# A change to a kernel

A Trainium2 kernel in Tile for eight cores. Each change is traced through the code before it is run; then its result is given, and at the end why.

## The inputs

From the reference program:

~~~python
D_MODEL = 1024
BATCH = 1
SEQ = 1024
DEPTH = 2
D_MIX = D_MODEL
N_MIXERS = 4
D_GROUP = D_MIX // N_MIXERS
MLA_HEADS = 4
MLA_Q_RANK = D_MODEL // 4
MLA_KV_RANK = D_MODEL // 8
MLA_NOPE = 64
MLA_ROPE = 32
MLA_V = D_GROUP // MLA_HEADS
ROPE_THETA = 10000.0
CONV_WIDTH = 3
CONV_CH = D_GROUP
POOL_WINDOWS = (2, 4, 8, 16)
POOL_GROUPS = len(POOL_WINDOWS)
POOL_CH = D_GROUP // POOL_GROUPS
SWA_HEADS = 4
SWA_KV_HEADS = 2
SWA_HEAD_DIM = D_GROUP // SWA_HEADS
SWA_WINDOW = 128
BLOCK = 128
D_FF = -(-8 * D_MODEL // (3 * 256)) * 256
RMS_EPS = 1e-6
IN_SPLITS = (MLA_Q_RANK, MLA_KV_RANK, MLA_ROPE,
             CONV_CH, CONV_CH, CONV_CH,
             D_GROUP,
             SWA_HEADS * SWA_HEAD_DIM,
             SWA_KV_HEADS * SWA_HEAD_DIM,
             SWA_KV_HEADS * SWA_HEAD_DIM)
D_IN = sum(IN_SPLITS)
kernel_name = "hybrid_parallel_mla_conv_pool_swa"
_drawn_inputs = setup_float32
def setup_float32(seed: int = 0) -> dict:
    key = jax.random.key(0)
    ks = jax.random.split(key, 17)
    f32 = jnp.float32
    def dense(k, shape, fan_in):
        return jax.random.normal(k, shape, f32) * fan_in ** -0.5
    def gain(k, shape):
        return 1.0 + 0.05 * jax.random.normal(k, shape, f32)
    return {
        "x": jax.random.normal(ks[0], (BATCH, SEQ, D_MODEL), f32),
        "attn_norm": gain(ks[1], (DEPTH, D_MODEL)),
        "w_in": dense(ks[2], (DEPTH, D_MODEL, D_IN), D_MODEL),
        "mla_q_norm": gain(ks[3], (DEPTH, MLA_Q_RANK)),
        "w_uq": dense(ks[4], (DEPTH, MLA_Q_RANK, MLA_HEADS * (MLA_NOPE + MLA_ROPE)), MLA_Q_RANK),
        "mla_kv_norm": gain(ks[5], (DEPTH, MLA_KV_RANK)),
        "w_ukv": dense(ks[6], (DEPTH, MLA_KV_RANK, MLA_HEADS * (MLA_NOPE + MLA_V)), MLA_KV_RANK),
        "conv_w": dense(ks[7], (DEPTH, CONV_WIDTH, CONV_CH), CONV_WIDTH),
        "pool_w": dense(ks[8], (DEPTH, POOL_GROUPS, POOL_CH, POOL_CH), POOL_CH),
        "pool_scale": gain(ks[9], (DEPTH, D_GROUP)),
        "swa_sinks": 0.5 * jax.random.normal(ks[10], (DEPTH, SWA_HEADS), f32),
        "mix_norm": gain(ks[11], (DEPTH, D_MIX)),
        "w_o": dense(ks[12], (DEPTH, D_MIX, D_MODEL), D_MIX),
        "ffn_norm": gain(ks[13], (DEPTH, D_MODEL)),
        "w_gate_up": dense(ks[14], (DEPTH, D_MODEL, 2 * D_FF), D_MODEL),
        "w_down": dense(ks[15], (DEPTH, D_FF, D_MODEL), D_FF),
        "final_norm": gain(ks[16], (D_MODEL,)),
    }
def setup_float32(seed=0):
    import zlib
    import numpy as np
    out = dict(_drawn_inputs(seed))
    spreads = {}
    factors = {'mla_q_norm': 2.682}
    for name, (base, spread) in spreads.items():
        noise = np.random.default_rng([zlib.crc32(name.encode()), seed]).standard_normal(out[name].shape)
        drawn = base * np.exp(spread * noise) if base else spread * noise
        out[name] = __import__('jax').numpy.asarray(drawn.astype(out[name].dtype))
    for name, factor in factors.items():
        out[name] = (out[name] * factor).astype(out[name].dtype)
    return out
def setup_inputs():
    return {k: jnp.asarray(v).astype(jnp.bfloat16) for k, v in setup_float32(0).items()}
~~~

## The kernel

This version passes the check below. Parts that the changes do not touch are left out, as marked.

~~~python
import math
from contextlib import ExitStack, contextmanager
import ml_dtypes
import numpy as np
import concourse.bass as bass
import concourse.replica_groups as rg
import concourse.tile as tile
from concourse import mybir
F32 = mybir.dt.float32
BF16 = mybir.dt.bfloat16
ALU = mybir.AluOpType
ACTF = mybir.ActivationFunctionType
AX = mybir.AxisListType
POOL = mybir.EngineType.Pool
ENGINES = [mybir.EngineType.PE, mybir.EngineType.DVE, mybir.EngineType.Activation, mybir.EngineType.Pool, mybir.EngineType.SP]
DEP = mybir.DependencyInfo(mybir.DependencyClass.Sync, mybir.DependencyReason.DATA)
L, S, D, DIN, DFF = 2, 1024, 1024, 1952, 2816
EPS = 1e-6
NEG = -1e30
GROUPS = [list(range(8))]
# ... lines 21 to 26 stand in the diff
    return {
        "x": (None, ("core_a", "core_b", "hbm"), None),
        "w_down": (None, "hbm", None),
    }
def _bf(a):
    return np.ascontiguousarray(np.asarray(a, dtype=np.float32).astype(ml_dtypes.bfloat16))
def _tables():
    inv = 1.0 / (10000.0 ** (np.arange(0, 32, 2, dtype=np.float32) / 32))
    ang = np.arange(S, dtype=np.float32)[:, None] * inv[None, :].astype(np.float32)
    c, s = np.cos(ang), np.sin(ang)
    tokc = np.concatenate([c, c], 1)
    toks = np.concatenate([-s, s], 1)
    tok = np.concatenate([tokc, toks], 1).astype(np.float32).reshape(8, 128, 64)
    ct = np.tile(tokc.T, (4, 1)).reshape(128, 8, 128).transpose(1, 0, 2)
    st = np.tile(toks.T, (4, 1)).reshape(128, 8, 128).transpose(1, 0, 2)
    rot = np.ascontiguousarray(np.concatenate([ct, st], 2), dtype=np.float32)
# ... lines 43 to 51 left out
    for b in range(8):
        ok = (dist >= 0) & (dist < 128) & (b * 128 + k >= 0)
        for h in range(4):
            sl = 2.0 ** (-8.0 * (h + 1) / 4)
            bias[b, :, h] = np.where(ok, -sl * dist, NEG)
    band = np.zeros((8, 128, 2, 4, 128), np.float32)
    t = np.arange(128)[None, :]
    for b in range(8):
        for half in range(2):
            src = (np.arange(128) - (128 if half == 0 else 0))[:, None]
            if half == 0 and b == 0:
                continue
            for g, w in enumerate((2, 4, 8, 16)):
                cnt = np.minimum(b * 128 + t + 1, w)
                m = np.where((src <= t) & (src > t - w), 1.0 / cnt, 0.0)
                band[b, :, half, g] = m - (src == t)
    halo = np.ones((8, 128, 1), np.float32)
    halo[0] = 0.0
    f32t = np.ascontiguousarray(np.concatenate([tok, rot, halo], 2))
    return f32t, _bf(mask), _bf(bias.reshape(8, 128, 1024)), _bf(band.reshape(8, 128, 1024)), _bf(np.eye(128))
def _route(arm, r, me=None):
    base = arm.logical - arm.logical % 8
    src = rg.logical_to_physical_core_id(arm.logical if me is None else base + me, 0)
    dst = rg.logical_to_physical_core_id(base + r, 0)
    to = rg.CoreAddress.from_physical(dst)
    return to.pnc, to.rid, rg.get_dma_mask_from_physical(src, dst)
# ... lines 78 to 81 left out
def kernel(tc: tile.TileContext, ins: dict, outs: list) -> None:
# ... lines 83 to 85 left out
    t_mask = nc.inline_tensor(mask_np, name="t_mask")
# ... lines 87 to 91 left out
    V, A, P, T, SP = nc.vector, nc.scalar, nc.gpsimd, nc.tensor, nc.sync
    w_in, w_o, wgu, wd = ins["w_in"], ins["w_o"], ins["w_gate_up"], ins["w_down"]
    with ExitStack() as es:
        const = es.enter_context(tc.tile_pool(name="const", bufs=1))
        wpool = es.enter_context(tc.tile_pool(name="wpool", bufs=1))
        fpool = es.enter_context(tc.tile_pool(name="fpool", bufs=1))
        act = es.enter_context(tc.tile_pool(name="act", bufs=1))
        act2 = es.enter_context(tc.tile_pool(name="act2", bufs=2))
        small = es.enter_context(tc.tile_pool(name="small", bufs=4))
        ps = es.enter_context(tc.tile_pool(name="ps", bufs=2, space=bass.MemoryType.PSUM))
        es.enter_context(tc.manual_schedule(engines=set(ENGINES)))
        inflight = []
        def bulk(out, in_):
# ... lines 105 to 107 left out
            inflight.append(d.ins.name)
# ... lines 109 to 114 left out
        def load_mix(l, between):
            r = w_in[l].rearrange("(k p) c -> p k c", p=128)
            b = wpool.tile([128, 8, 768], BF16, name="wb")
            c = wpool.tile([128, 8, 768], BF16, name="wc", tag="wc")
            for t, c0, src in ((b, 256, KS), (None, 0, 0), (c, 256, UC), (c, 0, GC), (c, 512, UP), (b, 0, QS), (b, 512, GB)):
                if t is None:
                    between()
                    continue
                for k in (0, 4):
                    bulk(t[:, k:k + 4, c0:c0 + 256], r[:, k:k + 4, src:src + 256])
            return b, c
        def load_wo(l):
            w = wpool.tile([128, 8, D], BF16, name="wo", tag="wc")
# ... lines 128 to 131 left out
        gus, dns = {}, {}
        def load_gu(l, c):
            fts = CHUNKS[c]
# ... lines 135 to 140 left out
            gus[c] = gu
        def load_dn(l, c):
            fts = CHUNKS[c]
            dn = fpool.tile([128, len(fts), D], BF16, name=f"dn{c}")
# ... lines 145 to 147 left out
            dns[c] = dn
        wuq, wukv = [], []
        def load_up(l):
            t = act.tile([128, 2, 384], BF16, name="wuq")
            SP.dma_start(out=t[:], in_=ins["w_uq"][l].rearrange("(k p) c -> p k c", p=128))
            wuq.append(t)
            t = const.tile([128, 512], BF16, name="wukv")
            SP.dma_start(out=t[:], in_=ins["w_ukv"][l])
            wukv.append(t)
        def load_poolw(l, eng):
            for g in range(4):
                lo = (g % 2) * 64
                eng.dma_start(out=poolz[lo:lo + 64, g // 2, lo:lo + 64], in_=ins["pool_w"][l, g])
        x_bf = act.tile([128, D], BF16, name="x_bf", tag="rec0")
        SP.dma_start(out=x_bf[:], in_=ins["x"][0, :, :])
        eye = const.tile([128, 128], BF16, name="eye")
        SP.dma_start(out=eye[:], in_=t_eye[:, :])
# ... lines 165 to 169 left out
        P.dma_start(out=tf[:], in_=t_f32[bass.ds(pid, 1), :, :].rearrange("o p f -> (o p) f"))
        tokC, tokS = tf[:, 0:32], tf[:, 32:64]
# ... lines 172 to 175 left out
        P.dma_start(out=gkv[:], in_=ins["mla_kv_norm"][:, :].partition_broadcast(128))
        P.dma_start(out=gq[:], in_=ins["mla_q_norm"][:, :].partition_broadcast(128))
# ... lines 178 to 181 left out
        P.dma_start(out=rows[0:12, :], in_=ins["conv_w"][:, :, :].rearrange("l w (t c) -> (l w t) c", c=128))
        P.dma_start(out=rows[12:16, :], in_=ins["pool_scale"][:, :].rearrange("l (t c) -> (l t) c", c=128))
        P.dma_start(out=rows[16:32, :], in_=ins["mix_norm"][:, :].rearrange("l (t c) -> (l t) c", c=128))
        maskt = const.tile([128, S], BF16, name="maskt")
        biast = const.tile([128, 4, 256], BF16, name="biast")
        band = const.tile([128, 2, 4, 128], BF16, name="band")
        wb, wc = load_mix(0, lambda: bulk(maskt[:], t_mask[bass.ds(pid, 1), :, :].rearrange("o p f -> (o p) f")))
        bulk(band[:], t_band[bass.ds(pid, 1), :, :].rearrange("o p (s g t) -> (o p) s g t", s=2, g=4))
# ... lines 190 to 194 left out
        fing = const.tile([128, D], BF16, name="fing")
        ones = const.tile([128, 128], BF16, name="ones")
        V.memset(ones[:], 1.0)
        neghalf = const.tile([128, 1], F32, name="neghalf")
        V.memset(neghalf[:], -0.5)
# ... lines 200 to 205 left out
        x = const.tile([128, D], F32, name="x")
        eyef = const.tile([128, 128], F32, name="eyef")
        wqr = const.tile([128, 2, 2, 128], BF16, name="wqr")
        cdiag = const.tile([128, 3, 2, 128], BF16, name="cdiag")
        def prep_qr(l):
            src = wuq[l][:].rearrange("p k (h e) -> p k h e", h=4)
            for k in range(2):
                d0 = wqr[:, k, 0, :].rearrange("p (h e) -> p h e", h=4)
                d1 = wqr[:, k, 1, :].rearrange("p (h e) -> p h e", h=4)
                P.tensor_copy(d0[:], src[:, k, :, 64:96])
                P.tensor_copy(d1[:, :, 0:16], src[:, k, :, 80:96])
                P.tensor_copy(d1[:, :, 16:32], src[:, k, :, 64:80])
        def prep_uk(l):
            pt = ps.tile([128, 2, 128], BF16, name="pt", tag="t")
            for h in range(4):
                b = (h % 2) * 64
                T.transpose(pt[b:b + 64, h // 2, :], wukv[l][:, h * 128:h * 128 + 64], eye[:])
            for h in range(4):
                b = (h % 2) * 64
                A.copy(wukT[b:b + 64, h, :], pt[b:b + 64, h // 2, :])
        def prep_conv(l):
            for w in range(3):
                for i in range(2):
                    c = l * 6 + w * 2 + i
                    P.tensor_scalar(cdiag[:, w, i, :], eye[:], par[:, c:c + 1], None, ALU.mult)
        def rstd_of(ssq, n):
            t = small.tile([128, 1], F32, name="rs_t")
            V.tensor_scalar(t[:], ssq, 1.0 / n, EPS, ALU.mult, ALU.add)
# ... lines 234 to 254 stand in the diff
            A.activation(h[:, 512:1024], src[:, 512:1024], ACTF.Copy, scale=r[:])
            for i in range(2):
                pt = ps.tile([128, 4, 128], BF16, name="pt", tag="t")
                for k in range(4):
                    T.transpose(pt[:, k, :], h[:, i * 512 + k * 128:i * 512 + (k + 1) * 128], eye[:])
                gc = gcol[:, g + i * 4:g + i * 4 + 4].unsqueeze(2).to_broadcast([128, 4, 128])
                V.tensor_tensor(hT[:, i * 4:i * 4 + 4, :], pt[:], gc, ALU.mult)
            return hT
        @contextmanager
        def remote(dst, ring=False):
            with tc.collective(replica_groups=GROUPS, shared_outs=[dst], sems=1, alternate_barrier_sems=ring) as cc:
                yield cc
        def send_to(cc, dst, src, to, eight=False):
            (recv,) = cc.sems
            for arm in tc.SwitchCoreId([POOL], n=128):
                pnc, rid, m = _route(arm, to(arm.logical % 8))
                cc.remote_dma(dst, src, remote_sem=recv, pid=pnc, routing_id=rid, dma_engine_mask=_eight(m) if eight else m)
            cc.wait_inc(recv, 8 if eight else 16, acquire=[dst])
        sc = 1.0 / math.sqrt(96.0)
# ... lines 274 to 281 stand in the diff
                c = 16 + l * 8 + gi * 2 + t
                return par[:, c:c + 1]
            def proj(dst, w, c0):
                for k in range(8):
# ... lines 286 to 295 stand in the diff
                for k in range(8):
                    T.matmul(pcq[:], hT[:, k, :], wa[:, k, 0:256], start=(k == 0), stop=(k == 7))
                mine = act2.tile([128, 384], BF16, name="mine")
# ... lines 299 to 310 stand in the diff
                ssq = small.tile([128, 1], F32, name="ssq")
                A.activation(junk[:], pcq[:], ACTF.Square, accum_out=ssq[:])
                ptc = ps.tile([128, 128], BF16, name="pt", tag="t")
                T.transpose(ptc[:], mine[:, 128:256], eye[:])
                ptk = ps.tile([128, 128], BF16, name="pt", tag="t")
                T.transpose(ptk[:], krn[:].rearrange("p h e -> p (h e)"), eye[:])
                V.tensor_copy(mine[:, 0:128], ptc[:])
                A.copy(mine[:, 256:384], ptk[:])
# ... lines 319 to 328 stand in the diff
                A.copy(par[:], pp[:, 0:32])
                prep_uk(0)
            cqn = act.tile([128, 256], BF16, name="cqn")
            V.scalar_tensor_tensor(cqn[:], pcq[:], rq[:], gq[:, l, :], ALU.mult, ALU.mult)
            if l == 0:
                prep_conv(0)
                P.tensor_copy(eyef[:], eye[:])
                P.tensor_copy(x[:], x_bf[:])
            mine2 = act2.tile([128, HW], BF16, name="mine2")
            st = {}
            def p_kv():
                pv = ps.tile([128, 256], F32, name="pg", tag="g")
                proj(pv[:, 0:128], wb, 256)
                for k in range(8):
                    T.matmul(pv[:, 128:256], hT[:, k, :], wb[:, k, 384:512], start=(k == 0), stop=(k == 7))
                A.copy(mine2[:, 0:256], pv[:])
            def p_two(name, w, c0):
                t = ps.tile([128, 2, 128], F32, name="pg", tag="g")
                proj(t[:, 0, :], w, c0)
                proj(t[:, 1, :], w, c0 + 128)
                st[name] = t
            ucs = act.tile([128, 2, 128], F32, name="ucs")
            zx = act2.tile([128, 2, 130], BF16, name="zx")
            def p_up():
                pup = ps.tile([128, 256], F32, name="pu", tag="g")
                for k in range(8):
                    T.matmul(pup[:], hT[:, k, :], wc[:, k, 512:768], start=(k == 0), stop=(k == 7))
                st["up"] = pup
            def z_make():
                V.tensor_tensor(zx[:, :, 2:130], st["gc"][:], ucs[:], ALU.mult)
                V.tensor_copy(mine2[:, 256:260].rearrange("p (t s) -> p t s", t=2), zx[:, :, 128:130])
            p_kv()
            pt = ps.tile([128, 2, 128], BF16, name="pt", tag="t")
            for k in range(2):
                T.transpose(pt[:, k, :], cqn[:, k * 128:(k + 1) * 128], eye[:])
            cqT = act.tile([128, 2, 128], BF16, name="cqT")
            V.tensor_copy(cqT[:], pt[:])
            if l == 1:
                p_two("uc", wc, 256)
                A.copy(ucs[:], st["uc"][:])
            pqn = ps.tile([128, 2, 128], F32, name="pt", tag="t")
            pqr = ps.tile([128, 2, 128], F32, name="pg", tag="g")
            for h in range(4):
                b = (h % 2) * 64
                for k in range(2):
                    T.matmul(pqn[b:b + 64, h // 2, :], wuq[l][:, k, h * 96:h * 96 + 64], cqT[:, k, :], start=(k == 0), stop=(k == 1))
            for m in range(2):
                for k in range(2):
                    T.matmul(pqr[:, m, :], wqr[:, k, m, :], cqT[:, k, :], start=(k == 0), stop=(k == 1))
            qn = act.tile([128, 2, 128], BF16, name="qn")
            A.copy(qn[:], pqn[:])
            q1 = act.tile([128, 128], F32, name="q1")
            q2 = act.tile([128, 128], F32, name="q2")
            V.tensor_tensor(q1[:], pqr[:, 0, :], cosT, ALU.mult)
            V.tensor_tensor(q2[:], pqr[:, 1, :], sinT, ALU.mult)
            if l == 1:
                p_two("gc", wc, 0)
            pls = [ps.tile([128, 2, 128], F32, name="pl", tag="t"), ps.tile([128, 2, 128], F32, name="pl", tag="t")]
            for h in range(4):
                T.matmul(pls[h // 2][:, h % 2, :], wukT[:, h, :], qn[:, h // 2, :], start=True, stop=True)
            for h in range(4):
                sl = slice(h * 32, (h + 1) * 32)
                V.tensor_tensor(qrz[sl, h, :], q1[sl, :], q2[sl, :], ALU.add)
            qlT = act.tile([128, 4, 128], BF16, name="qlT")
            A.copy(qlT[:, 0:2, :], pls[0][:])
            A.copy(qlT[:, 2:4, :], pls[1][:])
            if l == 1:
                z_make()
            PT = act.tile([128, 8, 4, 128], BF16, name="PT", tag="PT")
            sumA = small.tile([128, 4], F32, name="sumA")
            def scores(h):
                s = ps.tile([128, 1024], F32, name="psb", tag="s")
                for j in range(2):
                    T.matmul(s[:, j * 512:(j + 1) * 512], qlT[:, h, :], every[:, 4 * j:4 * j + 4, 0:128], start=True, stop=False)
                    T.matmul(s[:, j * 512:(j + 1) * 512], qrz[:, h, :], every[:, 4 * j:4 * j + 4, 256:384], start=False, stop=True)
                st["s", h] = s
            def smax(h):
                sm = act2.tile([128, 1024], F32, name="sm", tag="sm")
                mx = small.tile([128, 1], F32, name="mx")
                V.tensor_tensor_reduce(sm[:], st["s", h][:], maskt[:], 1.0, -3e38, ALU.add, ALU.max, mx[:])
                nm = small.tile([128, 1], F32, name="nm")
                V.tensor_scalar(nm[:], mx[:], -sc, None, ALU.mult)
                st["m", h] = sm, nm
            def sexp(h):
                sm, nm = st["m", h]
                pr = act2.tile([128, 1024], BF16, name="pr", tag="pr")
                A.activation(pr[:], sm[:], ACTF.Exp, bias=nm[:], scale=sc, accum_out=sumA[:, h:h + 1])
                st["p", h] = pr
            def ptrans(h):
                pr = st["p", h]
                pt = ps.tile([128, 8, 128], BF16, name="pt", tag="t")
                for j in range(8):
                    T.transpose(pt[:, j, :], pr[:, j * 128:(j + 1) * 128], eye[:])
                st["t", h] = pt
            def pcopy(h):
                V.tensor_copy(PT[:, :, h, :], st["t", h][:])
            def square_ch(y, gi):
                ysq = act2.tile([128, 2, 128], BF16, name="ysq")
                P.tensor_tensor(ysq[:], y[:], y[:], ALU.mult)
                st["q", gi] = y, ysq
            def ssq_ch(gi):
                y, ysq = st["q", gi]
                pss = ps.tile([128, 1], F32, name="pss", tag="t")
                for t in range(2):
                    T.matmul(pss[:], ysq[:, t, :], ones[:, 0:1], start=(t == 0), stop=(t == 1))
                r = rstd_of(pss[:], 256)
                rw = act2.tile([128, 128], F32, name="rw")
                P.tensor_scalar(rw[:], ones[:], r[:], None, ALU.mult)
                st["r", gi] = y, rw
            def scale_ch(gi):
                y, rw = st["r", gi]
                pss = ps.tile([128, 128], F32, name="pss", tag="t")
                T.matmul(pss[:], rw[:], eyef[:], start=True, stop=True)
                ys = act.tile([128, 2, 128], BF16, name=f"ys{gi}")
                for t in range(2):
                    V.scalar_tensor_tensor(ys[:, t, :], y[:, t, :], col(gi, t), pss[:], ALU.mult, ALU.mult)
                st["y", gi] = ys
            def qs_evac():
                pq2 = st["qs"]
                for h in range(4):
                    b, kb = (h % 2) * 64, (h // 2) * 64
                    A.activation(qsz[kb:kb + 64, h, :], pq2[b:b + 64, h // 2, :], ACTF.Copy, scale=0.125)
            def halo_send():
                A.copy(mine2[:, 260:516], st["up"][:])
                send_to(cc, hal[:], mine2[:], lambda r: (r + 1) % 8, eight=True)
# ... lines 454 to 459 left out
            if l == 1:
                p_up()
                wo = load_wo(1)
# ... lines 463 to 470 left out
                pcopy(0)
                p_two("qs", wb, 0)
                sexp(2)
                scores(3)
            else:
# ... lines 476 to 478 left out
                A.copy(ucs[:], st["uc"][:])
                smax(2)
                p_two("gc", wc, 0)
# ... lines 482 to 484 left out
                wo = load_wo(0)
# ... lines 486 to 490 left out
                halo_send()
                pcopy(0)
                scores(3)
            hP = act.tile([128, 8, 128], BF16, name="hP")
            live = ExitStack()
            cc = live.enter_context(remote(hP[:], ring=True))
            smax(3)
            ptrans(1)
            if l == 0:
                p_two("qs", wb, 0)
            qs_evac()
            pcopy(1)
# ... lines 503 to 509 stand in the diff
                T.matmul(sw[:], eye[:], biast[:, 2 * p:2 * p + 2, :], start=True, stop=False)
                for i in range(2):
                    h = 2 * p + i
# ... lines 513 to 525 stand in the diff
                V.tensor_reduce(m4[:, 2 * p:2 * p + 2], sws[p][:], AX.X, ALU.max)
            V.tensor_tensor(m4[:], m4[:], sinkb[:, l, :], ALU.max)
            nm4 = small.tile([128, 4], F32, name="nm4")
# ... lines 529 to 534 stand in the diff
            pm = ps.tile([128, 2, 128], F32, name="pt", tag="t")
            for t in range(2):
                T.matmul(pm[:, t, :], poolz[:, t, :], pb[:, t, :], start=True, stop=True)
            yc = act.tile([128, 2, 128], BF16, name="yc")
            for t in range(2):
                c = 12 + l * 2 + t
                A.activation(yc[:, t, :], pm[:, t, :], ACTF.Copy, scale=par[:, c:c + 1])
            square_ch(yc, 2)
            sp = act.tile([128, 4, 256], BF16, name="sp")
            sm4 = small.tile([128, 4], F32, name="sm4")
            for h in range(4):
                A.activation(sp[:, h, :], sws[h // 2][:, h % 2, :], ACTF.Exp, bias=nm4[:, h:h + 1], accum_out=sm4[:, h:h + 1])
            A.activation(es4[:], es4[:], ACTF.Exp)
            olT = act.tile([128, 4, 128], BF16, name="olT")
            pos = [ps.tile([128, 2, 128], F32, name="psb", tag="s") for _ in range(2)]
            def pv_pair(p):
# ... lines 551 to 573 stand in the diff
            for h in range(4):
                for j in range(2):
                    T.transpose(pt[:, j, h, :], sp[:, h, j * 128:(j + 1) * 128], eye[:])
            spT = act.tile([128, 2, 4, 128], BF16, name="spT")
            ya = act.tile([128, 4, 64], BF16, name="ya")
            V.tensor_tensor(ya[:], pa[:], rcA[:].unsqueeze(2).to_broadcast([128, 4, 64]), ALU.mult)
            V.tensor_copy(spT[:], pt[:])
            ssa = small.tile([128, 1], F32, name="ssa")
            A.activation(junk[:], ya[:].rearrange("p h e -> p (h e)"), ACTF.Square, accum_out=ssa[:])
            V.tensor_tensor(sm4[:], sm4[:], es4[:], ALU.add)
            V.reciprocal(sm4[:], sm4[:])
            ssq_ch(1)
            pta = ps.tile([128, 2, 128], BF16, name="pt", tag="t")
            for t in range(2):
                T.transpose(pta[:, t, :], ya[:].rearrange("p h e -> p (h e)")[:, t * 128:(t + 1) * 128], eye[:])
            yaT = act.tile([128, 2, 128], BF16, name="ys0")
            for t in range(2):
                A.activation(yaT[:, t, :], pta[:, t, :], ACTF.Copy, scale=col(0, t))
            st["y", 0] = yaT
            pd = ps.tile([128, 4, 64], F32, name="pt", tag="t")
            for h in range(4):
                b = (h // 2) * 64
                for j, vv in enumerate((hal, mine2)):
                    T.matmul(pd[:, h, :], spT[:, j, h, :], vv[:, 128 + b:192 + b], start=(j == 0), stop=(j == 1))
            yd = act.tile([128, 4, 64], BF16, name="yd")
            V.tensor_tensor(yd[:], pd[:], sm4[:].unsqueeze(2).to_broadcast([128, 4, 64]), ALU.mult)
            ssd = small.tile([128, 1], F32, name="ssd")
            A.activation(junk[:], yd[:].rearrange("p h e -> p (h e)"), ACTF.Square, accum_out=ssd[:])
            scale_ch(2)
            rd = rstd_of(ssd[:], 256)
# ... lines 604 to 618 stand in the diff
                T.transpose(ptd[:, t, :], ydn[:, t * 128:(t + 1) * 128], eye[:])
            ydT = act.tile([128, 2, 128], BF16, name="ys3")
            for t in range(2):
                A.activation(ydT[:, t, :], ptd[:, t, :], ACTF.Copy, scale=col(3, t))
# ... lines 623 to 638 stand in the diff
                load_up(1)
# ... lines 640 to 674 stand in the diff
                if l == 1:
# ... lines 676 to 685 stand in the diff
                    prep_uk(1)
                    prep_conv(1)
# ... lines 688 to 708 stand in the diff
            V.scalar_tensor_tensor(fo[:, sl], x[:, sl], r[:], fing[:, sl], ALU.mult, ALU.mult)
        for arm in tc.SwitchCoreId([POOL], n=128):
            me = arm.logical % 8
            if me == 0:
                fin.wait_entry_barrier(synchronizes=[fall[:]])
            for j in range(2):
                sl = slice(j * 512, (j + 1) * 512)
                if me == 0:
                    n = sum(bin(_route(arm, 0, me=k)[2]).count("1") for k in range(1, 8))
                    fin.wait_inc(fin.sems[j], n, acquire=[fall[:, :, sl]])
                else:
                    pnc, rid, m = _route(arm, 0)
                    fin.remote_dma(fall[:, me, sl], fo[:, sl], remote_sem=fin.sems[j], pid=pnc, routing_id=rid, dma_engine_mask=m)
        last.close()
        ov = out[0, :, :].rearrange("(r p) c -> p r c", p=128)
        SP.dma_start(out=ov[:, 0, :], in_=fo[:])
        for j in range(2):
            sl = slice(j * 512, (j + 1) * 512)
            SP.dma_start(out=ov[:, 1:5, sl], in_=fall[:, 1:5, sl])
            A.dma_start(out=ov[:, 5:8, sl], in_=fall[:, 5:8, sl])
~~~

## The check

Each version is built for the chip and then run in the instruction-level simulator with its race detector on. The run must end, and the outputs must be finite and agree with the reference within bounds. A version can fail by a data race, a semaphore race, a deadlock, NaN or inf, wrong values, a read of memory that it has not written, or a refusal by the build. The simulator fills memory that was never written with NaN and refuses most reads of bytes that still belong to an earlier tile. Tile gives a tile its slot at its first write; tiles of one tag take their slots in the order in which the code first writes them, while other ready work may be reordered; a deadlock over slots is found when the kernel is built. The race detector takes semaphore waits and drains, with what follows from them, as order. Queue order serves between TensorE's matmuls and transposes, except in the row-tile case below; on another engine it does not order a compute instruction's write after an earlier compute instruction's read, whatever the distance. It also counts as data races, when nothing orders them, two engines on one PSUM bank and 32-partition quadrant, reads included; two matmuls from different row tiles of one tiling mode into one bank and quadrant; and two Pool instructions in which different Q7 cores both read or both write the same 16 partitions, the cores being counted from each operand's start partition. A wait on an engine's compute instruction covers its earlier compute instructions. Most reads of SBUF or PSUM bytes last written under another tensor's name are refused, padding included.

## Change 1, to the kernel above

~~~diff
--- before.py
+++ after.py
@@ -21,6 +21,7 @@
 CQ, CKV, KR, GB, GC, UC, UP, QS, KS, VS = 0, 256, 384, 416, 672, 928, 1184, 1440, 1696, 1824
 FH = DFF // 2
 NFT = FH // 128
+PIECES = [(0, 512), (512, 768), (768, 1024)]
 CHUNKS = [[0, 1, 2], [3, 4, 5], [6, 7, 8], [9, 10]]
 HW = 516
 def input_shard_spec():
@@ -234,21 +235,61 @@
             r = small.tile([128, 1], F32, name="rs_r")
             P.tensor_tensor(r[:], t[:], neghalf[:], ALU.pow)
             return r
-        def square_half(src, j):
+        def square(src, lo, hi):
             junk = act.tile([128, 512], BF16, name="junk")
             ssq = small.tile([128, 1], F32, name="ssq")
-            A.activation(junk[:], src[:, j * 512:(j + 1) * 512], ACTF.Square, accum_out=ssq[:])
+            A.activation(junk[:, 0:hi - lo], src[:, lo:hi], ACTF.Square, accum_out=ssq[:])
             return ssq
-        def rms_finish(s0, s1):
-            t0 = small.tile([128, 1], F32, name="rs_a")
-            V.tensor_scalar(t0[:], s0[:], 1.0 / D, EPS, ALU.mult, ALU.add)
-            t1 = small.tile([128, 1], F32, name="rs_b")
-            V.scalar_tensor_tensor(t1[:], s1[:], 1.0 / D, t0[:], ALU.mult, ALU.add)
+        def rms_finish(ss):
+            v = small.tile([128, 1], F32, name="rs_v0")
+            V.tensor_scalar(v[:], ss[0][:], 1.0 / D, EPS, ALU.mult, ALU.add)
+            for i, q in enumerate(ss[1:]):
+                w = small.tile([128, 1], F32, name=f"rs_v{i + 1}")
+                V.scalar_tensor_tensor(w[:], q[:], 1.0 / D, v[:], ALU.mult, ALU.add)
+                v = w
             r = small.tile([128, 1], F32, name="rs_r")
-            P.tensor_tensor(r[:], t1[:], neghalf[:], ALU.pow)
-            return r
-        def norm_T(src, s0, s1, g):
-            r = rms_finish(s0, s1)
+            P.tensor_tensor(r[:], v[:], neghalf[:], ALU.pow)
+            return r, v
+        def raw_T(accs, g, ready):
+            xb = act.tile([128, D], BF16, name="h", tag="h")
+            xT = act.tile([128, 8, 128], BF16, name="hT")
+            ss, pts = [], []
+            def evac(i):
+                lo, hi = PIECES[i]
+                n = (hi - lo) // 128
+                gc = gcol[:, g + lo // 128:g + hi // 128].unsqueeze(2).to_broadcast([128, n, 128])
+                V.tensor_tensor(xT[:, lo // 128:hi // 128, :], pts[i][:, 0:n, :], gc, ALU.mult)
+            for i, (lo, hi) in enumerate(PIECES):
+                ready(i)
+                V.tensor_tensor(xb[:, lo:hi], accs[i], x[:, lo:hi], ALU.add)
+                ss.append(square(xb, lo, hi))
+                pt = ps.tile([128, 4, 128], BF16, name="pt", tag="t")
+                for k in range((hi - lo) // 128):
+                    T.transpose(pt[:, k, :], xb[:, lo + k * 128:lo + (k + 1) * 128], eye[:])
+                pts.append(pt)
+                if i == 1:
+                    evac(0)
+            evac(1)
+            evac(2)
+            return xT, ss
+        def x_add(accs):
+            for i, (lo, hi) in enumerate(PIECES):
+                V.tensor_tensor(x[:, lo:hi], accs[i], x[:, lo:hi], ALU.add)
+        def row_of(r):
+            rw = act2.tile([128, 128], F32, name="rw")
+            A.activation(rw[:], ones[:], ACTF.Copy, scale=r[:])
+            pr = ps.tile([128, 128], F32, name="pr", tag="s")
+            T.matmul(pr[:], rw[:], eyef[:], start=True, stop=True)
+            rr = act.tile([128, 128], F32, name="rr")
+            A.copy(rr[:], pr[:])
+            return rr
+        def normed(xT, rr):
+            h = act.tile([128, 8, 128], BF16, name="hTn")
+            for i in (0, 4):
+                V.tensor_tensor(h[:, i:i + 4, :], xT[:, i:i + 4, :], rr[:].unsqueeze(1).to_broadcast([128, 4, 128]), ALU.mult)
+            return h
+        def norm_T(src, ss, g):
+            r, _ = rms_finish(ss)
             h = act.tile([128, D], BF16, name="h", tag="h")
             hT = act.tile([128, 8, 128], BF16, name="hT")
             V.tensor_scalar(h[:, 0:512], src[:, 0:512], r[:], None, ALU.mult)
@@ -274,8 +315,7 @@
         gcol = const.tile([128, 32], F32, name="gcol")
         pp = ps.tile([128, 128], BF16, name="pt", tag="t")
         T.transpose(pp[:, 0:32], grow[:], eye[0:32, 0:32])
-        s0 = square_half(x_bf, 0)
-        s1 = square_half(x_bf, 1)
+        ss = [square(x_bf, 0, 512), square(x_bf, 512, 1024)]
         A.copy(gcol[:], pp[:, 0:32])
         for l in range(L):
             def col(gi, t):
@@ -286,10 +326,15 @@
                     T.matmul(dst, w[:, k, c0:c0 + 128], hT[:, k, :], start=(k == 0), stop=(k == 7))
             every = act.tile([128, 8, 384], BF16, name="every")
             with remote(every[:]) as cc:
-                hT = norm_T(x_bf if l == 0 else x, s0, s1, l * 8)
                 if l == 0:
+                    hT = norm_T(x_bf, ss, 0)
                     prep_qr(0)
-                pkv = ps.tile([128, 160], F32, name="pg", tag="g")
+                else:
+                    hT = xT
+                    rx, vx = rms_finish(ss)
+                    ev = small.tile([128, 1], F32, name="ev")
+                    V.tensor_scalar(ev[:], vx[:], EPS, None, ALU.mult)
+                pkv = ps.tile([128, 160], F32, name="pkv", tag="s")
                 for k in range(8):
                     T.matmul(pkv[:], hT[:, k, :], wa[:, k, 256:416], start=(k == 0), stop=(k == 7))
                 pcq = ps.tile([128, 256], F32, name="psb", tag="s")
@@ -299,12 +344,25 @@
                 junk = act.tile([128, 256], BF16, name="junk2")
                 ssq = small.tile([128, 1], F32, name="ssq")
                 A.activation(junk[:, 0:128], pkv[:, 0:128], ACTF.Square, accum_out=ssq[:])
-                r = rstd_of(ssq[:], 128)
+                if l == 1:
+                    rr = row_of(rx)
+                def rstd_c(q, n):
+                    if l == 0:
+                        return rstd_of(q, n)
+                    t = small.tile([128, 1], F32, name="rs_t")
+                    V.scalar_tensor_tensor(t[:], q, 1.0 / n, ev[:], ALU.mult, ALU.add)
+                    r = small.tile([128, 1], F32, name="rs_r")
+                    P.tensor_tensor(r[:], t[:], neghalf[:], ALU.pow)
+                    return r
+                r = rstd_c(ssq[:], 128)
                 k1 = small.tile([128, 32], F32, name="k1")
                 k2 = small.tile([128, 32], F32, name="k2")
-                V.tensor_tensor(k1[:], pkv[:, 128:160], tokC, ALU.mult)
-                V.tensor_tensor(k2[:, 0:16], pkv[:, 144:160], tokS[:, 0:16], ALU.mult)
-                V.tensor_tensor(k2[:, 16:32], pkv[:, 128:144], tokS[:, 16:32], ALU.mult)
+                for o, i0, tab in ((k1[:], 128, tokC), (k2[:, 0:16], 144, tokS[:, 0:16]), (k2[:, 16:32], 128, tokS[:, 16:32])):
+                    src = pkv[:, i0:i0 + tab.shape[1]]
+                    if l == 0:
+                        V.tensor_tensor(o, src, tab, ALU.mult)
+                    else:
+                        V.scalar_tensor_tensor(o, src, rx[:], tab, ALU.mult, ALU.mult)
                 V.scalar_tensor_tensor(mine[:, 128:256], pkv[:, 0:128], r[:], gkv[:, l, :], ALU.mult, ALU.mult)
                 krn = act.tile([128, 4, 32], BF16, name="krn")
                 V.tensor_tensor(krn[:], k1[:].unsqueeze(1).to_broadcast([128, 4, 32]), k2[:].unsqueeze(1).to_broadcast([128, 4, 32]), ALU.add)
@@ -319,10 +377,13 @@
                 (recv,) = cc.sems
                 inc = cc.remote_dma_broadcast_einops(every[:], mine[:], remote_sem=recv, repeat="R p f -> S p R f")
                 cc.wait_inc(recv, inc, acquire=[every[:]])
+                if l == 1:
+                    hT = normed(xT, rr)
+                    x_add(accO)
             hal = act.tile([128, HW], BF16, name=f"hal{l}")
             live = ExitStack()
             cc = live.enter_context(remote(hal[:], ring=True))
-            rq = rstd_of(ssq[:], 256)
+            rq = rstd_c(ssq[:], 256)
             if l == 0:
                 pp = ps.tile([128, 128], BF16, name="pt", tag="t")
                 T.transpose(pp[:, 0:32], rows[:], eye[0:32, 0:32])
@@ -503,7 +564,13 @@
             sexp(3)
             ptrans(2)
             V.tensor_scalar(zx[:, :, 0:2], hal[:, 256:260].rearrange("p (t s) -> p t s", t=2), halo1, None, ALU.mult)
-            pcopy(2)
+            pcp = ps.tile([128, 2, 128], F32, name="pg", tag="g")
+            for g in range(4):
+                b = (g % 2) * 64
+                for i, src in enumerate((hal, mine2)):
+                    T.matmul(pcp[b:b + 64, g // 2, :], src[:, 260 + g * 64:324 + g * 64], band[:, i, g, :], start=(i == 0), stop=(i == 1))
+            pb = act.tile([128, 2, 128], BF16, name="pb")
+            A.copy(pb[:], pcp[:])
             sws = []
             for p in range(2):
                 sw = ps.tile([128, 2, 256], F32, name="pg", tag="g")
@@ -513,13 +580,9 @@
                     T.matmul(sw[:, i, 0:128], qsz[:, h, :], hal[:, 0:128], start=False, stop=False)
                     T.matmul(sw[:, i, 128:256], qsz[:, h, :], mine2[:, 0:128], start=False, stop=(i == 1))
                 sws.append(sw)
-            pcp = ps.tile([128, 2, 128], F32, name="pt", tag="t")
-            for g in range(4):
-                b = (g % 2) * 64
-                for i, src in enumerate((hal, mine2)):
-                    T.matmul(pcp[b:b + 64, g // 2, :], src[:, 260 + g * 64:324 + g * 64], band[:, i, g, :], start=(i == 0), stop=(i == 1))
-            pb = act.tile([128, 2, 128], BF16, name="pb")
-            A.copy(pb[:], pcp[:])
+            pgb = ps.tile([128, 2, 128], F32, name="psb", tag="s")
+            proj(pgb[:, 0, :], wb, 512)
+            proj(pgb[:, 1, :], wb, 640)
             ptrans(3)
             m4 = small.tile([128, 4], F32, name="m4")
             for p in range(2):
@@ -529,6 +592,9 @@
             V.tensor_scalar(nm4[:], m4[:], -1.0, None, ALU.mult)
             es4 = small.tile([128, 4], F32, name="es4")
             V.tensor_tensor(es4[:], nm4[:], sinkb[:, l, :], ALU.add)
+            pcopy(2)
+            gbt = act.tile([128, 2, 128], F32, name="gbt")
+            V.tensor_copy(gbt[:], pgb[:])
             pcopy(3)
             rcA = small.tile([128, 4], F32, name="rcA")
             V.reciprocal(rcA[:], sumA[:])
@@ -551,23 +617,18 @@
                 for j in range(8):
                     T.matmul(pos[p][:], every[:, j, 128:256], PT[:, j, 2 * p:2 * p + 2, :], start=(j == 0), stop=(j == 7))
             pv_pair(0)
-            pgb = ps.tile([128, 2, 128], F32, name="pt", tag="t")
-            proj(pgb[:, 0, :], wb, 512)
-            proj(pgb[:, 1, :], wb, 640)
-            gbt = act.tile([128, 2, 128], F32, name="gbt")
-            V.tensor_copy(gbt[:], pgb[:])
             pv_pair(1)
             pcc = ps.tile([128, 2, 128], F32, name="pt", tag="t")
             for t in range(2):
                 for w in range(3):
                     T.matmul(pcc[:, t, :], cdiag[:, w, t, :], zx[:, t, w:w + 128], start=(w == 0), stop=(w == 2))
             V.tensor_copy(olT[:, 0:2, :], pos[0][:])
-            V.tensor_copy(olT[:, 2:4, :], pos[1][:])
+            A.copy(olT[:, 2:4, :], pos[1][:])
             yb = act.tile([128, 2, 128], BF16, name="yb")
             V.tensor_tensor(yb[:], pcc[:], gbt[:], ALU.mult)
             square_ch(yb, 1)
             ssq_ch(2)
-            pa = ps.tile([128, 4, 64], F32, name="pt", tag="t")
+            pa = ps.tile([128, 4, 64], F32, name="psb", tag="s")
             for h in range(4):
                 T.matmul(pa[:, h, :], olT[:, h, :], wukv[l][:, h * 128 + 64:h * 128 + 128], start=True, stop=True)
             pt = ps.tile([128, 2, 4, 128], BF16, name="pt", tag="t")
@@ -604,15 +665,18 @@
             ra = rstd_of(ssa[:], 256)
             ydn = act.tile([128, 256], BF16, name="ydn")
             V.tensor_scalar(ydn[:], yd[:].rearrange("p h e -> p (h e)"), rd[:], None, ALU.mult)
-            acca = [ps.tile([128, 512], F32, name="psb", tag="s") for _ in range(2)]
+            acca = ps.tile([128, 1024], F32, name="psb", tag="s")
             accs = [ps.tile([128, 512], F32, name="acc", tag="g") for _ in range(2)]
-            def out_proj(ac, gi, first, last):
-                for j in range(2):
-                    sl = slice(j * 512, (j + 1) * 512)
+            accs.append(ps.tile([128, 512], F32, name="psb", tag="s"))
+            accs = [a[:, 0:hi - lo] for a, (lo, hi) in zip(accs, PIECES)]
+            def out_proj(gi, first=False, last=False):
+                for a, (lo, hi) in zip(accs, PIECES):
                     for t in range(2):
-                        T.matmul(ac[j][:], st["y", gi][:, t, :], wo[:, 2 * gi + t, sl], start=(first and t == 0), stop=(last and t == 1))
-            out_proj(acca, 0, True, True)
-            out_proj(accs, 2, True, False)
+                        T.matmul(a, st["y", gi][:, t, :], wo[:, 2 * gi + t, lo:hi], start=(first and t == 0), stop=(last and t == 1))
+            for j in range(2):
+                for t in range(2):
+                    T.matmul(acca[:, j * 512:(j + 1) * 512], yaT[:, t, :], wo[:, t, j * 512:(j + 1) * 512], start=(t == 0), stop=(t == 1))
+            out_proj(2, first=True)
             scale_ch(1)
             ptd = ps.tile([128, 2, 128], BF16, name="pt", tag="t")
             for t in range(2):
@@ -623,16 +687,47 @@
             st["y", 3] = ydT
             for j in range(2):
                 sl = slice(j * 512, (j + 1) * 512)
-                V.scalar_tensor_tensor(x[:, sl], acca[j][:], ra[:], x[:, sl], ALU.mult, ALU.add)
-            out_proj(accs, 1, False, False)
-            out_proj(accs, 3, False, True)
-            ss = []
-            for j in range(2):
-                sl = slice(j * 512, (j + 1) * 512)
-                V.tensor_tensor(x[:, sl], accs[j][:], x[:, sl], ALU.add)
-                ss.append(square_half(x, j))
-            hT = norm_T(x, ss[0], ss[1], 16 + l * 8)
-            send_to(cc, hP[:], hT[:], lambda r: r ^ 1)
+                V.scalar_tensor_tensor(x[:, sl], acca[:, sl], ra[:], x[:, sl], ALU.mult, ALU.add)
+            out_proj(1)
+            def out_proj_3(i):
+                lo, hi = PIECES[i]
+                for t in range(2):
+                    T.matmul(accs[i], ydT[:, t, :], wo[:, 6 + t, lo:hi], start=False, stop=(t == 1))
+            xT, ss = raw_T(accs, 16 + l * 8, lambda i: out_proj_3(i))
+            x_add(accs)
+            rx, _ = rms_finish(ss)
+            fgu, fdn = dict(gus), dict(dns)
+            aa = act.tile([128, 2, NFT, 128], BF16, name="aa", tag="PT")
+            aT = [aa[:, s] for s in range(2)]
+            def gate_up(c, s, mid=None):
+                n = len(CHUNKS[c])
+                src = xT if s == 0 else hP
+                pg = ps.tile([128, 3, 128], F32, name="pg", tag="g")
+                pu = ps.tile([128, 3, 128], F32, name="pu", tag="t")
+                for u, dst in ((0, pg), (1, pu)):
+                    for i in range(n):
+                        for k in range(8):
+                            T.matmul(dst[:, i, :], fgu[c][:, k, u, i * 128:(i + 1) * 128], src[:, k, :], start=(k == 0), stop=(k == 7))
+                    if u == 0 and mid is not None:
+                        mid()
+                g, u = pg, pu
+                if s == 0:
+                    rb = st["rr"][:].unsqueeze(1).to_broadcast([128, n, 128])
+                    g = act2.tile([128, 3, 128], F32, name="gs", tag="sm")
+                    V.tensor_tensor(g[:, 0:n], pg[:, 0:n], rb, ALU.mult)
+                    u = act2.tile([128, 3, 128], F32, name="us", tag="sm")
+                th = act2.tile([128, 3, 128], F32, name="th", tag="pr")
+                A.activation(th[:, 0:n], g[:, 0:n], ACTF.Tanh, scale=0.5)
+                if s == 0:
+                    V.tensor_tensor(u[:, 0:n], pu[:, 0:n], rb, ALU.mult)
+                V.scalar_tensor_tensor(th[:, 0:n], th[:, 0:n], 1.0, g[:, 0:n], ALU.add, ALU.mult)
+                f0 = CHUNKS[c][0]
+                V.scalar_tensor_tensor(aT[s][:, f0:f0 + n, :], th[:, 0:n], 0.5, u[:, 0:n], ALU.mult, ALU.mult)
+            def send_h():
+                st["rr"] = row_of(rx)
+                hn = normed(xT, st["rr"])
+                send_to(cc, hP[:], hn[:], lambda r: r ^ 1)
+            gate_up(0, 0, send_h)
             live.close()
             if l == 0:
                 wa = load_wa(1)
@@ -640,35 +735,18 @@
                 wb, wc = load_mix(1, lambda: None)
                 load_poolw(1, SP)
                 SP.dma_start(out=fing[:], in_=ins["final_norm"][:].partition_broadcast(128))
-            fgu, fdn = dict(gus), dict(dns)
-            if l == 0:
                 for c in (0, 1):
                     load_gu(1, c)
                     load_dn(1, c)
-            aa = act.tile([128, 2, NFT, 128], BF16, name="aa", tag="PT")
-            aT = [aa[:, s] for s in range(2)]
-            def gate_up(c, s):
-                n = len(CHUNKS[c])
-                src = hT if s == 0 else hP
-                pg = ps.tile([128, 3, 128], F32, name="pg", tag="g")
-                pu = ps.tile([128, 3, 128], F32, name="pu", tag="t")
-                for u, dst in ((0, pg), (1, pu)):
-                    for i in range(n):
-                        for k in range(8):
-                            T.matmul(dst[:, i, :], fgu[c][:, k, u, i * 128:(i + 1) * 128], src[:, k, :], start=(k == 0), stop=(k == 7))
-                th = act2.tile([128, 3, 128], F32, name="th", tag="pr")
-                A.activation(th[:, 0:n], pg[:, 0:n], ACTF.Tanh, scale=0.5)
-                V.scalar_tensor_tensor(th[:, 0:n], th[:, 0:n], 1.0, pg[:, 0:n], ALU.add, ALU.mult)
-                f0 = CHUNKS[c][0]
-                V.scalar_tensor_tensor(aT[s][:, f0:f0 + n, :], th[:, 0:n], 0.5, pu[:, 0:n], ALU.mult, ALU.mult)
-            def down(accs, s, cs, js=(0, 1)):
-                for j in js:
-                    for c in cs:
-                        for i, ft in enumerate(CHUNKS[c]):
-                            T.matmul(accs[j][:], aT[s][:, ft, :], fdn[c][:, i, j * 512:(j + 1) * 512], start=(ft == 0), stop=(ft == NFT - 1))
+            def down(acc, s, cs, lo, hi):
+                for c in cs:
+                    for i, ft in enumerate(CHUNKS[c]):
+                        T.matmul(acc, aT[s][:, ft, :], fdn[c][:, i, lo:hi], start=(ft == 0), stop=(ft == NFT - 1))
+            def down_p(cs):
+                for j in range(2):
+                    down(accP[j][:], 1, cs, j * 512, (j + 1) * 512)
             rec = act.tile([128, D], BF16, name="rec")
             with remote(rec[:], ring=True) as cc:
-                gate_up(0, 0)
                 gate_up(1, 0)
                 gate_up(0, 1)
                 gate_up(1, 1)
@@ -676,10 +754,10 @@
                     fall = wpool.tile([128, 8, D], BF16, name="fall", tag="wc")
                     P.memset(fall[:, 1:8, :], 0.0)
                 accP = [ps.tile([128, 512], F32, name="psb", tag="s") for _ in range(2)]
-                down(accP, 1, [0])
+                down_p([0])
                 gate_up(2, 0)
                 gate_up(2, 1)
-                down(accP, 1, [1])
+                down_p([1])
                 gate_up(3, 0)
                 if l == 0:
                     prep_qr(1)
@@ -688,21 +766,27 @@
                 gate_up(3, 1)
                 snd = act.tile([128, D], BF16, name="snd", tag="h")
                 for j in range(2):
-                    down(accP, 1, [2, 3], (j,))
+                    down(accP[j][:], 1, [2, 3], j * 512, (j + 1) * 512)
                     (A.copy if j == 0 else V.tensor_copy)(snd[:, j * 512:(j + 1) * 512], accP[j][:])
                 send_to(cc, rec[:], snd[:], lambda r: r ^ 1)
             if l == L - 1:
                 last = ExitStack()
                 fin = last.enter_context(tc.collective(replica_groups=GROUPS, shared_outs=[fall[:]], sems=2, alternate_barrier_sems=True))
-            accO = [ps.tile([128, 512], F32, name="acc", tag="g") for _ in range(2)]
+            accO = [ps.tile([128, 512], F32, name="psb", tag="s")] + [ps.tile([128, 512], F32, name="acc", tag="g") for _ in range(2)]
+            accO = [a[:, 0:hi - lo] for a, (lo, hi) in zip(accO, PIECES)]
             V.tensor_tensor(x[:], x[:], rec[:], ALU.add)
+            def down_o(i):
+                lo, hi = PIECES[i]
+                down(accO[i], 0, [0, 1, 2, 3], lo, hi)
+            if l == 0:
+                xT, ss = raw_T(accO, 8, down_o)
+                continue
             ss = []
-            for j in range(2):
-                down(accO, 0, [0, 1, 2, 3], (j,))
-                V.tensor_tensor(x[:, j * 512:(j + 1) * 512], accO[j][:], x[:, j * 512:(j + 1) * 512], ALU.add)
-                ss.append(square_half(x, j))
-            s0, s1 = ss
-        r = rms_finish(s0, s1)
+            for i, (lo, hi) in enumerate(PIECES):
+                down_o(i)
+                V.tensor_tensor(x[:, lo:hi], accO[i], x[:, lo:hi], ALU.add)
+                ss.append(square(x, lo, hi))
+        r, _ = rms_finish(ss)
         fo = act.tile([128, D], BF16, name="fo", tag="h")
         for j in range(2):
             sl = slice(j * 512, (j + 1) * 512)
~~~

### Trace

1. Hunks in order.
- `PIECES`: three column ranges, 512, 256 and 256 wide.
- `square`, `rms_finish`, `raw_T`, `x_add`, `row_of` and `normed` are new or reworked. They use, among others, SBUF tags `h`, `hT`, `hTn`, `rr`, `rw`, and PSUM tags `t` (three `pt`) and `s` (`pr`).
- Layer head: layer 1 uses `hT = xT` and adds `ev`; `pkv` moves from tag `g` to tag `s`.
- `rstd_c`, the key rotation with `rx`, and `row_of(rx)` in layer 1.
- `hT = normed(xT, rr)` and `x_add(accO)` after the broadcast.
- `pcp` moves to `g`, `pgb` and `pa` to `s`; `pcopy(2)` moves later; one `olT` copy moves to ScalarE.
- `acca` becomes one two-bank tile; `accs` becomes three tiles (`g`, `g`, `s`).
- The FFN takes unnormalised `xT`; `gate_up(0, 0, send_h)` moves up and the loads move after it.
- `accO` becomes `s`, `g`, `g`; layer 0 ends in `raw_T(accO, 8, down_o)` and `continue`.

2. PSUM budget. Tag `s` holds at most `[128, 1024]` F32, 4096 bytes, two banks; `bufs=2` gives 4 banks. Tag `t` is at most `[128, 8, 128]` BF16 or `[128, 2, 4, 128]` BF16, 2048 bytes, 2 banks in all. Tag `g` is 2048 bytes, 2 banks in all. The total is 8, the bank count the Trainium skill gives. Nothing can grow: each tag has exactly two slots.

3. Is the layer-1 algebra right without normalising first? `vx` is mean square plus EPS and `rx = vx^-0.5`. The normalised statistic is `q*rx*rx/n + EPS`, so the combined factor is `(q/n + EPS*vx)^-0.5`. The code computes `q * 1.0/n + ev` with `ev = vx*EPS`, then the power. This agrees. The rotary keys need a plain `rx`, and `V.scalar_tensor_tensor(o, src, rx[:], tab, ALU.mult, ALU.mult)` supplies it. The widths are 32, 16, 16, as `tab.shape[1]` gives.

4. `row_of`: `rw[k, m] = r[k]`, so `rw.T @ eyef` gives `r[n]` in every row, the right free-axis broadcast for `xT`, whose free axis is tokens. `gate_up(…, 0)` multiplies both `pg` and `pu` by `rb`; the peer receives `hn`, already normalised. The values close.

5. Slots in the attention tail. `pcp`, `sw0`, `sw1` in `g`: `sw1` needs `pcp` back, released by `A.copy(pb[:], pcp[:])`, which sits ahead of it. `ptrans(2)` and `ptrans(3)` fill `t`; `pcopy(2)` and `pcopy(3)` precede `pm` on VectorE. In `s`: `pgb` is freed by `V.tensor_copy(gbt[:], pgb[:])` before `pos[1]`; `pa` follows `pos[0]`, freed by the `olT` copy; `acca` follows `pos[1]`, freed by `A.copy`; `accs[2]` follows `pa`, freed by `ya`. Each releaser is traced earlier and depends on nothing later.

6. `raw_T` in the FFN entry: the third `pt` needs a slot of `t`; `evac(0)` is issued at `i == 1`, before the third piece. `x_add(accs)` follows immediately, freeing both `g` slots and one `s` slot before `gate_up(0, 0)` writes `pg` and before `row_of` writes `pr`. Here the accumulators are drained before any new tile of their tag.

7. The layer boundary lacks that drain. At the end of layer 0, `accP` holds both `s` slots until the two `snd` copies. `accO[0]`, `psb` tag `s`, is first written in `down_o(0)` and takes slot 0; `accO[1]` and `accO[2]` take both `g` slots. `raw_T` reads them into `xb`, and the branch ends with `continue`, with no `x_add`. The remaining readers are the three instructions of `x_add(accO)` in layer 1.

8. Question: how many tiles of `s` are live at the head of layer 1? First writes in code order are `accO[0]`, `pkv`, `pcq`, `pr`. `pkv` takes slot 1 once `accP[1]` is gone. `pcq` is the third. Slot 1 still holds `pkv`, slot 0 still holds `accO[0]`.

9. Could `pkv` give slot 1 back in time? Its readers are the Square on ScalarE, the three rotary products and the scaling into `mine[:, 128:256]`. None needs `pcq`: `ssq` comes from `pkv`, `ev` and `rx` from layer 0's sums. On ScalarE the Square comes ahead of the `rw` write and of `rr`. So `pkv` can be drained while TensorE waits, and `pcq` can take slot 1. Two live tiles, `accO[0]` and `pcq`, then fill `s`. This corrects the count in step 8: the stop is not necessarily at `pcq`, unless slots are handed out strictly in turn.

10. Next is `pr`, the fourth tile, written by `T.matmul(pr[:], rw[:], eyef[:], ...)`. `pcq` is read last by `V.scalar_tensor_tensor(cqn[:], pcq[:], rq[:], ...)`, after the broadcast block. `accO[0]` is read last by `x_add(accO)`. Neither slot is free, so `pr` waits on one of them.

11. Can either releaser run first? In code order VectorE reaches `V.tensor_copy(mine[:, 0:128], ptc[:])`, which needs `T.transpose(ptc[:], ...)`; on TensorE that comes behind the `pr` matmul. Past it stands `normed(xT, rr)`, which needs `rr`, copied from `pr`. `x_add(accO)` stands behind both, and `cqn` later still. The circle is: `pr` waits for the release of `accO[0]` or `pcq`; both releases are on VectorE behind `normed`; `normed` waits for `rr`; `rr` waits for `pr`.

12. Could reordering break it? `x_add(accO)` depends only on `accO` and `x`, so a free scheduler could pull it forward. The kernel enters `tc.manual_schedule(engines=set(ENGINES))` with all five engines listed, which by its name leaves each queue in written order. Under that reading the cycle stands for every timing. The residual doubt lies here.

13. Remaining places. `hTn`, `rr` and `xT` in single-buffer tags have all earlier readers before the new write. The shapes of `accs[i]` and `accO[i]` are 512, 256, 256, matching the slices. `down` starts each bank at `ft == 0` and stops at `NFT - 1 = 10`. SBUF gains about 2.5 KiB from `hTn` and `rr`; the full sum cannot be formed from the printed lines.

14. Weighing: arithmetic, flags and tail slots hold. The one fault is at the start of layer 1, where `accO[0]` stays alive in `s` across `pkv`, `pcq` and `pr`, and its last reader is queued behind work that needs `pr`. It recurs on every schedule that keeps the written order, and the build finds such slot cycles. The forecast is a deadlock, reported at build.

Verdict before the run: it deadlocks (chance of passing: 14 in 100).

### Result

The version deadlocked.

~~~text
concourse.bass_interp.DeadlockException: Deadlock detected!
Tile pr_1834 (needed by I-1835, InstMatmult from kernel.py::282) is waiting for a slot of tag 's' of pool 'ps' (bufs=2); all of that tag's slots are held by psb_1732, psb_1819.
Tile wo_2004 (needed by I-2005, InstDMACopy from kernel.py::106) is waiting for a slot of tag 'wc' of pool 'wpool' (bufs=1); all of that tag's slots are held by wc_1157.
If the tiles on a line above must be live at the same time, raise bufs= for their tag or give some of them another tag.
Core 0, ins I-1837, InstTensorCopy from kernel.py::284 deadlocked waiting for instruction I-1835, InstMatmult from kernel.py::282 to complete in instruction I-1837
Core 0, ins I-1851, InstActivation from kernel.py::370 deadlocked waiting for instruction I-1837, InstTensorCopy from kernel.py::284 to start in instruction I-1851
Core 0, ins I-1853, InstMatmult from kernel.py::372 deadlocked waiting for instruction I-1835, InstMatmult from kernel.py::282 to start in instruction I-1853
Core 0, ins I-1855, InstMatmult from kernel.py::374 deadlocked waiting for instruction I-1853, InstMatmult from kernel.py::372 to start in instruction I-1855
Core 0, ins I-1856, InstTensorCopy from kernel.py::375 deadlocked waiting for instruction I-1853, InstMatmult from kernel.py::372 to complete in instruction I-1856
Core 0, ins I-1857, InstTensorCopy from kernel.py::376 deadlocked waiting for instruction I-1855, InstMatmult from kernel.py::374 to complete in instruction I-1857
Core 0, ins I-1857, InstTensorCopy from kernel.py::376 deadlocked waiting for instruction I-1851, InstActivation from kernel.py::370 to start in instruction I-1857
Core 0, ins I-1857, InstTensorCopy from kernel.py::376 deadlocked waiting for instruction I-1853, InstMatmult from kernel.py::372 to start in instruction I-1857
[cut]
~~~

## Trying a fix

Steps 8 to 11 found it: `pr_1834` waits in tag `s` behind `psb_1732` (`accO[0]`) and `psb_1819` (`pcq`), whose releases stand behind `normed`. `wo_2004` is downstream. `pr` needs another tag; `g` holds `accO[1]` and `accO[2]`, while `t` is already drained.

~~~diff
--- before.py
+++ after.py
@@ -279,5 +279,5 @@
             rw = act2.tile([128, 128], F32, name="rw")
             A.activation(rw[:], ones[:], ACTF.Copy, scale=r[:])
-            pr = ps.tile([128, 128], F32, name="pr", tag="s")
+            pr = ps.tile([128, 128], F32, name="pr", tag="t")
             T.matmul(pr[:], rw[:], eyef[:], start=True, stop=True)
             rr = act.tile([128, 128], F32, name="rr")
~~~

`evac(1)` and `evac(2)` drain tag `t` before either call of `row_of`, and `A.copy(rr[:], pr[:])` frees `pr` before `ptk` or a later `pu` needs its slot. `x_add(accO)` then runs and frees `accO`. PSUM stays at eight banks, since 512 bytes fit a slot of `t`. The risk left is a hidden SBUF overflow, a race around the moved send, or wrong values; most checks of the trace speak against these. Chance of passing: 72 in 100.

The patched version passed the check.

The run confirms that the circle over tag `s` is gone, that `wo_2004` needed no mend of its own, and that the feared overflow, race or wrong values did not show; the patched version was not run on a chip. The patch cures the fault and gives up no part of the change. It also moves the `pr` of `send_h`, which was not at fault. Putting `x_add(accO)` ahead of `row_of(rx)` is another place, not tested.

## Why change 1 failed

The rule is in the checker's terms and the kernel's `bufs=2`: a tag has two slots, taken at first write in the order of the code; and a slot comes back only after its tile's last read or write. Before the change, both `accO` tiles stood in tag `g`, layer 0 read them into `x` before it ended, and there was no `pr`. The change puts `accO[0]` in tag `s`, moves its last read behind `normed` in layer 1, and writes in the same tag the `pr` that `normed` needs.

On a chip. The build stops while the instructions are being ordered, so no program exists and nothing reaches a chip.

The trace in hindsight. Steps 7 to 11 decided it, and they hold. Recounted: step 2's 4 + 2 + 2 banks make 8, step 13's growth is 2048 + 512 bytes, and step 10 rightly calls `pr` the fourth tile of the tag in the write order it lists. Step 9 rightly corrected step 8: the stop came at `pr`, not at `pcq`. Step 12 rested on a guess from the name `manual_schedule`; the deadlock settles that doubt for `x_add(accO)` on VectorE, which was not pulled forward. Step 11 left out ScalarE's Square of `pcq`, a reader that also stands behind the `rr` copy.

To carry over. When an accumulator's last read is moved later, or tiles are added to its tag, list the tiles of that tag first written between the accumulator's first write and that read. Then check that each such write for which the read must wait, through data or through an engine's queue, can get its slot without that read, as `pkv` and `pcq` could and `pr` could not.
